# A change to a kernel

A Trainium2 kernel in raw Bass. Each change is traced through the code before it is run; then its result is given, and at the end why.

## The inputs

From the reference program:

~~~python
D_MODEL = 2048
BATCH = 1
SEQ = 256
DEPTH = 1
DILATED_GROUPS = ((128, 1), (512, 4), (2048, 16))
N_ATTN_GROUPS = len(DILATED_GROUPS)
HEADS_PER_GROUP = 4
HEAD_DIM = 128
N_ATTN_HEADS = N_ATTN_GROUPS * HEADS_PER_GROUP
QKV_W = N_ATTN_HEADS * HEAD_DIM
ATTN_OUT = HEADS_PER_GROUP * HEAD_DIM
REL_BUCKETS = 32
REL_MAX_DIST = 2048
D_INNER = 2 * D_MODEL
SSM_HEAD_DIM = 64
SSM_HEADS = D_INNER // SSM_HEAD_DIM
SSM_GROUPS = 8
HEADS_PER_SSM_GROUP = SSM_HEADS // SSM_GROUPS
D_STATE = 128
CONV_K = 4
CHUNK = 128
CONV_DIM = D_INNER + 2 * SSM_GROUPS * D_STATE
D_FF = ((8 * D_MODEL // 3 + 255) // 256) * 256
SPLITS = (QKV_W, QKV_W, QKV_W, D_INNER, CONV_DIM, SSM_HEADS, D_MODEL, D_MODEL)
N_IN = sum(SPLITS)
EPS = 1e-6
BRANCH_WIDTH = D_MODEL // 2
N_BRANCH = 3
PLE_DIM = 256
NORM_EPS = 1e-6
LRU_BLOCK = 64
LRU_BLOCKS = BRANCH_WIDTH // LRU_BLOCK
CONV_WIDTH = 4
LRU_C = 8.0
NSA_HEADS = BRANCH_WIDTH // HEAD_DIM
NSA_KV_HEADS = 2
CMP_BLOCK = 32
CMP_STRIDE = 16
def setup_inputs(seed=0):
    out = dict(first_inputs(seed))
    for name, value in second_inputs(seed + 1).items():
        if name != "x":
            out[name + "_2"] = value
    return out
def setup_inputs(seed=0):
    import zlib
    import numpy as np
    out = dict(_drawn_inputs(seed))
    spreads = {}
    factors = {'b_mod': 3.621,
     'conv_b': 8.0,
     'd_skip': 4.404,
     'ssm_norm_w': 3.161,
     'conv_b_2': 2.744,
     'lru_ba_2': 52.161,
     'lru_bx_2': 22.084,
     'cmp_pos_2': 8.0,
     'nsa_q_gain_2': 8.0,
     'nsa_k_gain_2': 8.0,
     'fox_q_gain_2': 8.0,
     'fox_k_gain_2': 8.0}
    for name, (base, spread) in spreads.items():
        noise = np.random.default_rng([zlib.crc32(name.encode()), seed]).standard_normal(out[name].shape)
        drawn = base * np.exp(spread * noise) if base else spread * noise
        out[name] = jnp.asarray(drawn.astype(out[name].dtype))
    for name, factor in factors.items():
        out[name] = (out[name] * factor).astype(out[name].dtype)
    return out
~~~

## The kernel

This version passes the check below. Parts that the changes do not touch are left out, as marked.

~~~python
from contextlib import ExitStack
import numpy as np
import concourse.bass as bass
from concourse import mybir
F32 = mybir.dt.float32
F32R = mybir.dt.float32r
ALU = mybir.AluOpType
ACT = mybir.ActivationFunctionType
AX = mybir.AxisListType
P = 128
S = 256
D = 2048
DT = D // P
# ... lines 14 to 16 left out
FF_T = 5632 // P
# ... lines 18 to 29 left out
C0, E0 = {}, {}
_c = _e = 0
for _n, _k, _r in PHASES:
    C0[_n], E0[_n] = _c, _e
    _c, _e = _c + _k, _e + _r
CHUNKS = _c
KFO = 11
NFO = 64
# ... lines 38 to 50 left out
def one(i):
    return slice(i, i + 1)
def span(i, n):
    return slice(i, i + n)
def wide(i, n):
    return slice(i * n, i * n + n)
def first_and_second_block(nc, w16, w11, wm, cst_d, onehot, xt, pt, wab, cw2, out):
    ctx = ExitStack()
    with ctx:
        BASE = 16512
        CSTB = BASE + 98304
        W = CSTB + 9216
        def sb(name, shape, offset, dt=F32):
            return nc.alloc_sbuf_tensor_at(name, shape, dt, offset=offset)
# ... lines 65 to 72 stand in the diff
        ones = sb("ones", [P, P], CSTB + 5376)
        modT = sb("modT", [P, 96], CSTB + 5888)
# ... lines 75 to 77 left out
        gain1 = sb("gain1", [P, DT], CSTB + 7552)
# ... lines 79 to 83 left out
        cact = sb("cact", [P, 16], CSTB + 7808)
# ... lines 85 to 87 left out
        rstd = sb("rstd", [P, S], CSTB + 8192)
        def C(name, a=0, n=1):
            return cst[:, CO[name] + a:CO[name] + a + n]
# ... lines 91 to 93 left out
        xT = sb("xT", [P, DT, S], W)
        sqT = sb("sqT", [P, DT, S], W + 16384)
        mraw_a = sb("mraw_a", [P, 4, 4, 512], W + 36864)
        mraw_b = sb("mraw_b", [P, 4, 4, 512], W + 57344)
# ... lines 98 to 105 stand in the diff
        att_lo = sb("att_lo", [P, 4, S], W + 53248, F32R)
        dtr = sb("dtr", [64, S], W + 57344)
# ... lines 108 to 113 left out
        gsr = sb("gsr", [P, 8, S], W + 49152)
# ... lines 115 to 118 left out
        accS = sb("accS", [P, DT, S], W + 32768)
# ... lines 120 to 193 left out
        pw = ctx.enter_context(nc.psum_tensor("pw", [P, 6, 512], F32))
# ... lines 195 to 197 left out
        br_d = nc.dram_tensor("br_d", [4, 3 * 512], F32, kind="Internal").ap()
# ... lines 199 to 206 stand in the diff
        cst_in = sem("cst_in")
        x_in = sem("x_in")
# ... lines 209 to 219 stand in the diff
        rq, rm, rv, rs = sem("rms_squares"), sem("rms_sum"), sem("rms_recip"), sem("rms_root")
        acts_ok = sem("acts_ok")
# ... lines 222 to 237 left out
        ssq_mm, ssq_v, ssq_r, grp = sem("ssq_mm"), sem("ssq_v"), sem("ssq_r"), sem("grp_done")
        gs_st, gs_in = sem("gs_st"), [sem("gs_in0"), sem("gs_in1")]
# ... lines 240 to 252 left out
        POST0, _p = {}, 0
# ... lines 254 to 257 left out
        NMOD1 = 8
# ... lines 259 to 268 left out
        RIDES = {b: [b + 1] for b in range(1, 7)} | {NSA_B + b: [2 * b, 2 * b + 1] for b in range(4)}
# ... lines 270 to 339 stand in the diff
                    sp.wait_ge(out_st, 16 * n)
                sp.dma_start(out[:, n * 4 * S:(n + 1) * 4 * S],
                             x2T[:, 4 * n:4 * n + 4, :].rearrange("p k n -> p (k n)")).then_inc(out_st, 16)
            sp.wait_ge(out_st, 64)
# ... lines 344 to 420 stand in the diff
                        pe.matmul(acc, wh, xl, start=False, stop=False)
                        mm = pe.matmul(acc, wl, xh, start=False, stop=last)
# ... lines 423 to 438 stand in the diff
                        pe.wait_ge(quarter_lo, 4 * n + k // 4 + 1)
                    return acts(k)
                chunk(c, e, rhs)
            def rms(n, src):
# ... lines 443 to 445 left out
                mm.then_inc(rm, 1)
            def rms_summed(n, cols):
                pe.wait_ge(rq, n)
# ... lines 449 to 472 stand in the diff
            def gs_chunk(c):
                chunk(C0["gs"] + c, E0["gs"] + c, acts)
# ... lines 475 to 539 left out
            def group(i, h, gg):
# ... lines 541 to 577 left out
                    mm.then_inc(y_mm, 1)
# ... lines 579 to 592 stand in the diff
                        pe.wait_ge(sm, n)
                    return rhs(k)
                return f
            def ys(k):
                return y_hi[:, k, :], y_lo[:, k, :]
            for h in range(2):
                for i in range(0, 2):
# ... lines 600 to 637 stand in the diff
                        rhs = lambda k, q=q: (hid_hi[:, KFO * q + k, :], hid_lo[:, KFO * q + k, :])
# ... lines 639 to 642 left out
            pe.wait_ge(post, 4 + POST0["fo"])
# ... lines 644 to 647 left out
            def sixteen(ph, rhs=acts, first=None):
                def part(i):
                    for j in range(8):
                        chunk(C0[ph] + j + 8 * i, E0[ph] + j + 8 * i, first if first and i + j == 0 else rhs)
                part(0)
# ... lines 653 to 660 stand in the diff
                        pe.wait_ge(evac, eh - 1)
                        for m in range(ms):
                            for k in range(kts):
# ... lines 664 to 672 stand in the diff
                    pe.wait_ge(acts_ok, n)
# ... lines 674 to 701 left out
            def head_sum(n, cols=512):
# ... lines 703 to 707 left out
                src = hq_[:, n % 2, :] if cols == 512 else kcs[:, 0, :]
# ... lines 709 to 718 left out
            for c in range(20):
# ... lines 720 to 725 left out
                if c - 2 in NSA_N:
                    head_sum(NSA_N.index(c - 2))
            pe.wait_ge(kp_ok, 1)
# ... lines 729 to 741 stand in the diff
                    mm.then_inc(used, 1)
            pe.wait_ge(evac, E0["cmp"] + 2)
# ... lines 744 to 758 left out
            def att_logits(b):
# ... lines 760 to 766 left out
                for r in range(4):
# ... lines 768 to 771 left out
                    kk = (kcT[:, 15 * kv:15 * kv + 15], nk[:, 12 + kv, 0:n], nk[:, 16 + kv, 0:n], fx[:, 8 + h, 0:n])[kind]
# ... lines 773 to 776 left out
            def att_turn(b):
# ... lines 778 to 780 left out
                src = (lg3 if kind == 3 else lg2)[:, b % 2]
# ... lines 782 to 834 left out
            pe.wait_ge(post, 4 + POST0["w2"])
# ... lines 836 to 844 left out
            for i in range(1, 4):
                for j in range(4):
# ... lines 847 to 864 stand in the diff
            def root(n, o, v):
                act.wait_ge(rv, n)
                act.activation(o, v, ACT.Sqrt).then_inc(rs, 1)
# ... lines 868 to 870 left out
            act.activation(cact[:, :], C("c", 0, 16), ACT.Silu).then_inc(cact_ok, 1)
            act.wait_ge(x_in, 16)
            act.activation(sqT[:, :, :], xT[:, :, :], ACT.Square).then_inc(rq, 1)
            for n in range(2):
                act.activation(nudge[:, n:n + 1], C("c", n, 1), ACT.Copy).then_inc(silu_d, 1)
            act.activation(nudge[:, 2:3], C("c"), ACT.Copy).then_inc(s0_ev, 1)
            root(1, rstd[:, :], sqT[:, 0, :])
            def hi_quarter(n, src):
# ... lines 879 to 902 stand in the diff
            act.activation(aneg[0:64, :], C("alog")[0:64, :], ACT.Exp).then_inc(spe, 1)
            act.wait_ge(brow_mm, 1)
            for g in range(3):
                ins = act.activation(brow[:, g, :], pw[0:4, g, :], ACT.Copy)
            ins.then_inc(brow_ev, 1)
# ... lines 908 to 930 left out
            def bias(u):
                j, q = UNITS[u]
                nk = P * (q + 1)
                src = bass.AP(tensor=bw_d.tensor, offset=bw_d.offset + j * P * 1536 + 255 - P * q,
# ... lines 935 to 963 left out
            def group(i, h, gg):
# ... lines 965 to 996 left out
                act.activation(rstd[:, :], cv[:, 0, :], ACT.Sqrt).then_inc(ssq_r, 1)
            def to_tm(ph, j, i, stride, base, c, e, buf, **kw):
                idx = POST0[ph] + base + stride * i
                act.wait_ge(post, idx + 1)
# ... lines 1001 to 1007 stand in the diff
                ph = f"sp{h}"
# ... lines 1009 to 1045 left out
                temps("ga", i + 1, tm, lambda j: ACT.Sigmoid, first=i)
            act.wait_ge(acts_ok, 2)
            act.dma_start(x1[:, :, :], xt).then_inc(x_in, 16)
            temps("wo", 4, tm, lambda j: ACT.Copy)
# ... lines 1050 to 1056 left out
            temps("fi", FF_T // 2, tf, lambda j: ACT.Copy if j % 2 else ACT.Silu)
# ... lines 1058 to 1219 left out
            for c in range(2):
                split_hi(C0["ple"] + c + 1)
                for h in range(2):
                    act.wait_ge(used, 2 * (C0["ple"] + c) + h + 1)
                    for r in range(2):
                        e = E0["ple"] + 4 * c + 2 * h + r
                        m = 8 * c + 4 * h + 2 * r
                        act.activation(eT[:, m:m + 2, :], accp[:, e % 2, :].rearrange("p (m n) -> p m n", m=2), ACT.Copy).then_inc(evac, 1)
            act.wait_ge(evac, E0["pg"])
            act.activation(sqF[:, :, :], eT[:, :, :], ACT.Square).then_inc(rq, 1)
            for j in range(4):
# ... lines 1231 to 1233 left out
                if j == 0:
                    root(5, rstd[:, :], sqF[:, 0, :])
# ... lines 1236 to 1247 stand in the diff
                return dve.tensor_tensor(lo, src, hi.bitcast(F32), ALU.subtract)
            def rms_root(n, ss, v, width, r=None, sems=None):
                r = rstd[:, :] if r is None else r
                sm, sv, sr, tmp, rec = sems
                dve.wait_ge(sm[0], sm[1])
                dve.tensor_scalar(v, ss, 1.0 / width, EPS, ALU.mult, ALU.add)
                dve.drain()
                dve.reciprocal(rec, v).then_inc(sv, 1)
                dve.wait_ge(sr[0], sr[1])
                newton(r, v, tmp)
            def newton(r, v, tmp):
# ... lines 1259 to 1262 left out
                dve.tensor_scalar(tmp, tmp, -0.5, 1.5, ALU.mult, ALU.add)
# ... lines 1264 to 1291 stand in the diff
                dve.wait_ge(spe, n)
# ... lines 1293 to 1307 left out
                dve.drain()
# ... lines 1309 to 1319 stand in the diff
                dve.scalar_tensor_tensor(gain[:, t], modT[:, sc + 4 * m:sc + 4 * m + 4], 1.0, norm[:, t], ALU.add, ALU.mult)
                dve.drain()
                for k in range(4 * m, 4 * m + 4):
# ... lines 1323 to 1353 stand in the diff
            split_lo(38)
# ... lines 1355 to 1363 left out
            dve.tensor_scalar(dts[:, 2, 0:P], dts[:, 1, 0:P], dts[:, 1, P - 1:P], -1.0, ALU.subtract, ALU.mult).then_inc(ac_ok, 1)
# ... lines 1365 to 1412 left out
            def group(i, h, gg):
# ... lines 1414 to 1475 left out
                rms_root(None, pw[:, 5, 0:S], cv[:, 1, :], 512,
                         sems=((ssq_mm, 4 * g + 4), ssq_v, (ssq_r, g + 1), xdd[:, 0:S], cv[:, 0, :]))
# ... lines 1478 to 1480 left out
                dve.drain()
                k = wide(i * 2 + gg, 4)
# ... lines 1483 to 1505 stand in the diff
                    four(0)
                for i in range(first or int(last), n - last):
                    four(i)
                if last:
                    four(n - 1)
            for h in range(2):
                for i in range(0, 2):
                    group(i, h, 0)
                    group(i, h, 1)
# ... lines 1515 to 1521 stand in the diff
                    dve.drain()
# ... lines 1523 to 1527 left out
            for c in range(4):
                split_lo(C0["ap"] + c + 1)
            def gate_a(i, j, s):
                m = one(i * 4 + j)
                if j % 4 == 0:
                    dve.wait_ge(gs_in[j // 4], i * 8 + 16)
                dve.tensor_tensor(accS[:, m, :], accS[:, m, :], gsr[:, j:j + 1, :], ALU.mult)
                dve.tensor_tensor(t2[:, j % 2, :].rearrange("p (a n) -> p a n", a=1), accA[:, m, :], tm[:, s:s + 1, :], ALU.mult).then_inc(post, 1)
                dve.drain()
# ... lines 1537 to 1543 stand in the diff
                m = one(i * 4 + j)
                dve.scalar_tensor_tensor(x1[:, m, :], tm[:, s:s + 1, :], modT[:, one(i * 4 + (32 + j))], x1[:, m, :],
                                         ALU.mult, ALU.add).then_inc(post, 1)
                dve.drain()
                dve.tensor_tensor(sq1[:, 14:15, :], x1[:, m, :], x1[:, m, :], ALU.mult)
                dve.drain()
# ... lines 1550 to 1556 stand in the diff
            for m in range(4):
# ... lines 1558 to 1560 left out
            dve.drain().then_inc(acts_ok, 1)
            def hidden(i, j, s):
                if j % 2:
# ... lines 1564 to 1566 left out
                    dve.drain()
# ... lines 1568 to 1576 stand in the diff
            dve.drain()
            sqt = hf[:, 0:1, :]
            for i in range(0, 8):
                for m in range(2):
# ... lines 1581 to 1583 left out
                    dve.wait_ge(evac, (E0["fo"] + m + 2 * i) + 1)
                    k = one(i * 2 + m)
                    dve.scalar_tensor_tensor(x1r[:, k, :], tf[:, (POST0["fo"] + m) % 2:(POST0["fo"] + m) % 2 + 1, :],
                                             modT[:, one(i * 2 + (80 + m))], x1r[:, k, :], ALU.mult, ALU.add).then_inc(post, 1)
# ... lines 1588 to 1877 left out
    sp = f("w_ssm_proj")[0]
# ... lines 1879 to 1904 left out
    hidden = f("cmp_w1_2")[0].reshape(8, 8, P, 256).transpose(0, 2, 1, 3).reshape(8, 1, P, 16, P)
    chunks += [tiles(w2[:, o2["lx"]]), tiles(w2[:, o2["lg"]]), branch(0), tiles(w2[:, mg[0]]),
               tiles(gates(w2)), tiles(w2[:, o2["q"]]), tiles(w2[:, o2["kv"]]), hidden,
               tiles(w2[:, o2["ng"]]), branch(1), tiles(w2[:, mg[1]]),
               tiles(w2[:, o2["fx"]]), tiles(w2[:, o2["fg"]]), branch(2), tiles(w2[:, mg[2]]),
               tiles(f("w_out_2")[0]),
               f("w_ple_2")[0].reshape(2, P, 2, 8, P).transpose(2, 1, 3, 0, 4).reshape(2, P, 16, P),
               tiles(f("w_ple_gate_2")[0])]
    w16 = np.concatenate([c.reshape(-1, P, 16, P) for c in chunks])
    w11 = np.ascontiguousarray(tiles(f("w_ffn_out")[0], KFO).reshape(NFO, P, KFO, P))
    wm = np.ascontiguousarray(f("w_mod")[0].reshape(4, 4, P, 24, 512).transpose(3, 0, 2, 1, 4))
# ... lines 1916 to 1920 left out
    put("bmod", per_tile(f("b_mod")[0]))
    put("n1", per_tile(f("norm1_w")[0]))
# ... lines 1923 to 1941 left out
    for name, src in (("gnq", "nsa_q_gain_2"), ("gnk", "nsa_k_gain_2"), ("gfq", "fox_q_gain_2"), ("gfk", "fox_k_gain_2")):
# ... lines 1943 to 1961 left out
def kernel(**inputs):
# ... lines 1963 to 1968 left out
    args = [nc.dram_tensor(k, arrays[k].shape, _mybir.dt.float32, kind="ExternalInput").ap() for k in _NAMES]
    args.append(nc.dram_tensor("out_dram", (P, DT * S), _mybir.dt.float32, kind="ExternalOutput").ap())
# ... lines 1971 to 1974 left out
~~~

## The check

Each version is built for the chip and then run in the instruction-level simulator with its race detector on. The run must end, and the outputs must be finite and agree with the reference within bounds. A version can fail by a data race, a semaphore race, a deadlock, NaN or inf, wrong values, a read of memory that it has not written, or a refusal by the build. The simulator fills memory that was never written with NaN and refuses most reads of bytes that still belong to an earlier tile.

## Change 1, to the kernel above

~~~diff
--- before.py
+++ after.py
@@ -65,8 +65,8 @@
         def sem(name):
             return ctx.enter_context(nc.semaphore(name))
         raw = sb("raw", [P, 4, 16, P], BASE)
-        whi = sb("whi", [P, 2, 16, P], BASE + 32768, F32R)
-        wlo = sb("wlo", [P, 2, 16, P], BASE + 49152, F32R)
+        wlo = sb("wlo", [P, 4, 16, P], BASE, F32R)
+        whi = sb("whi", [P, 4, 16, P], BASE + 32768, F32R)
         act_hi = sb("act_hi", [P, DT, S], BASE + 65536, F32R)
         act_lo = sb("act_lo", [P, DT, S], BASE + 81920, F32R)
         cst = sb("cst", [P, NCST], CSTB)
@@ -98,8 +98,7 @@
         mraw_c = sb("mraw_c", [P, 2, 4, 512], W + 73728)
         macc = sb("macc", [P, 512], W + 98304)
         macp = sb("macp", [P, 512], W + 100352)
-        macc1 = sb("macc1", [P, 512], W + 69632)
-        macp1 = sb("macp1", [P, 512], W + 71680)
+        cz = sb("cz", [P, 16, 64], W + 69632)
         qkv = sb("qkv", [P, 36, S], W)
         vnat = sb("vnat", [P, 2, 12, P], W + 36864)
         att_hi = sb("att_hi", [P, 4, S], W + 49152, F32R)
@@ -199,8 +198,7 @@
         bw_d = nc.dram_tensor("bw_d", [4, P, 3 * 512], F32, kind="Internal").ap()
         raw_in = [sem(f"raw_in{i}") for i in range(4)]
         hi_done = sem("hi_done")
-        lo_a = sem("lo_a")
-        lo_b = sem("lo_b")
+        lo_done = sem("lo_done")
         used = sem("used")
         evac = sem("evac")
         post = sem("post")
@@ -209,11 +207,11 @@
         ones_ok = sem("ones_ok")
         mod_in = [sem(f"mod_in{j}") for j in range(4)]
         mod_used = sem("mod_used")
-        modp_used = sem("modp_used")
         quarter = sem("quarter")
         quarter_hi = sem("quarter_hi")
         quarter_lo = sem("quarter_lo")
         cact_ok = sem("cact_ok")
+        cz_ok = sem("cz_ok")
         macc_ok = sem("macc_ok")
         mod_mm = sem("mod_mm")
         mod_ok = sem("mod_ok")
@@ -270,70 +268,54 @@
         CLOSED = [n for n, b in enumerate(BATCH) if b[0] >= 2]
         UNITS = [(j, q) for j in range(4) for q in (1, 0)]
         GS = [[3 + 2 * u, 4 + 2 * u] if u < 5 else [8 + u] for u in range(8)]
+        MORDER = [0, 4, 1, 5, 2, 6, 3, 7] + list(range(8, 24))
+        MSTAGES = [(0, 14, mraw_a, 4), (14, 17, mraw_b, 4), (17, 19, mraw_b, 4), (19, 20, mraw_b, 2), (20, 24, mraw_c, 2)]
+        MACC = (macc, macp)
+        MPIECE = {}
+        for n0, c0, k, per in ((8, 4, 24, 1.25), (14, C0["sp0"] + 4, 12, 1), (17, C0["sp1"] + 4, 8, 1),
+                               (19, C0["wo"] + 2, 4, 2), (20, C0["fi"] + 4, 16, 2)):
+            for i in range(k):
+                MPIECE.setdefault(c0 + int(i * per), []).append(4 * n0 + i)
+        MWAIT = {C0["sp0"] + 3: (grp, 5), C0["sp1"] + 3: (grp, 9), C0["fi"] + 3: (used, 2 * C0["fi"])}
+        MDVE = {c - 2: ms for c, ms in MPIECE.items()}
+        MLAST = {m // 4: c for c, ms in MDVE.items() for m in ms if m % 4 == 3}
+        MSUM = {c + 1: n for n, c in MLAST.items()}
+        MDONE = {c + 2: n for n, c in MLAST.items()}
+        def mod_slot(m):
+            for a, b, buf, ring in MSTAGES:
+                if 4 * a <= m < 4 * b:
+                    return buf[:, (m - 4 * a) % ring]
         block = ctx.enter_context(nc.Block())
         @block.sync
         def _(sp):
             sp.dma_start(cst[:, :], cst_d).then_inc(cst_in, 16)
-            def piece(b, j, ring=4):
-                src = wm[one(b), j].rearrange("a p k n -> p (a k) n")
-                if ring == 4 and b:
-                    sp.wait_ge(modp_used if j == 3 else mod_used, b if j == 3 else b * 3 + (j - 2))
-                elif ring == 2 and j == 1:
-                    sp.wait_ge(modp_used, b)
-                elif ring == 2:
-                    sp.wait_ge(mod_used, b * 3 + (0, 0, 1, 2)[j])
-                buf = (mraw_a, mraw_b, mraw_c)[stage]
-                sp.dma_start(buf[:, j % ring], src).then_inc(mod_in[j], 16)
-            def load(c, src, k=16, free=True):
-                if free:
-                    sp.wait_ge(lo_a, c - 3)
-                    sp.wait_ge(lo_b, c - 3)
-                sp.dma_start(raw[:, c % 4, 0:k, :], src.rearrange("a p k n -> p (a k) n")).then_inc(raw_in[c % 4], 16)
-            stage = 0
-            for b in range(2):
-                for j in (3, 0, 1, 2):
-                    piece(b, j)
-            sp.dma_start(xT[:, :, :], xt).then_inc(x_in, 16)
-            for b in range(2, NMOD1 - 1):
-                for j in (0, 3, 1, 2):
-                    piece(b, j)
-            load(0, w16[0:1], free=False)
-            for j in (3, 0, 1, 2):
-                piece(NMOD1 - 1, j)
-            for j in range(1, 4):
-                load(j, w16[j:j + 1], free=False)
-            def riding(n, c0, b0, js, ring=4):
-                for i in range(0, n):
-                    for j in range(8):
-                        load(c0 + j + 8 * i, w16[one(i * 8 + (c0 + j))])
-                        if j in js:
-                            n = js.index(j)
-                            piece(i + b0, (0, 3, 1, 2)[n] if ring == 4 else n, ring)
-            def plain(a, b, arr=None, off=0, k=16):
-                arr = w16 if arr is None else arr
-                n = (b - a) // 4
-                if n > 0:
-                    for i in range(0, n):
-                        for j in range(4):
-                            load(a + j + 4 * i, arr[one(i * 4 + (a + j - off))], k)
-                for c in range(a + 4 * n, b):
-                    load(c, arr[c - off:c - off + 1], k)
-            riding(4, 4, 8, (0, 1, 2, 3))
-            plain(36, C0["sp0"] + 4)
-            stage = 1
-            for h in range(2):
-                sp.wait_ge(grp, 4 * h + 5)
-                riding(2, C0[f"sp{h}"] + 4, 12 + 2 * h, (0, 1, 2, 3))
-                plain(C0[f"sp{h}"] + 20, C0["sp1"] + 4 if h == 0 else C0["ga"])
-            for n, ph in enumerate(("ga", "wo")):
-                riding(2, C0[ph], 16 + 2 * n, (0, 2, 4, 6), 2)
-            plain(C0["fi"], C0["fi"] + 4)
-            stage = 2
-            sp.wait_ge(used, 2 * C0["fi"])
-            riding(4, C0["fi"] + 4, 20, (0, 2, 4, 6), 2)
-            plain(C0["fi"] + 36, C0["fo"])
-            plain(C0["fo"], C0["fo"] + NFO, w11, C0["fo"], KFO)
-            plain(C0["lx"], CHUNKS, w16, NFO)
+            def piece(m):
+                for a, b, _, ring in MSTAGES:
+                    if 4 * a <= m < 4 * b and m >= 4:
+                        sp.wait_ge(mod_used, max(4 * a, m - ring + 1))
+                b = MORDER[m // 4]
+                sp.dma_start(mod_slot(m), wm[one(b), m % 4].rearrange("a p k n -> p (a k) n")).then_inc(mod_in[m % 4], 16)
+            def load(c):
+                if c >= 4:
+                    sp.wait_ge(used, 2 * (c - 4) + 2)
+                if C0["fo"] <= c < C0["lx"]:
+                    n = c - C0["fo"]
+                    sp.dma_start(raw[:, c % 4, 0:KFO, :], w11[n:n + 1].rearrange("a p k n -> p (a k) n")).then_inc(raw_in[c % 4], 16)
+                else:
+                    n = c if c < C0["fo"] else c - NFO
+                    sp.dma_start(raw[:, c % 4, :, :], w16[n:n + 1].rearrange("a p k n -> p (a k) n")).then_inc(raw_in[c % 4], 16)
+            for m in range(32):
+                if m == 4:
+                    sp.dma_start(xT[:, :, :], xt).then_inc(x_in, 16)
+                if m == 28:
+                    load(0)
+                piece(m)
+            for c in range(1, CHUNKS):
+                load(c)
+                if c in MWAIT:
+                    sp.wait_ge(*MWAIT[c])
+                for m in MPIECE.get(c, ()):
+                    piece(m)
             for n in range(4):
                 sp.wait_ge(out_ok, n + 1)
                 if n:
@@ -344,77 +326,25 @@
         NRUN = CHUNKS
         @block.gpsimd
         def _(pool):
-            def lo(c):
-                pool.wait_ge(hi_done, 2 * c + 1)
-                nc.gpsimd.tensor_tensor(wlo[:, c % 2, 0:8, :], raw[:, c % 4, 0:8, :],
-                                        whi[:, c % 2, 0:8, :].bitcast(F32), ALU.subtract).then_inc(lo_a, 1)
-            def run(a, b):
-                n = (b - a) // 16
-                if n > 0:
-                    for i in range(0, n):
-                        for j in range(16):
-                            lo(a + j + 16 * i)
-                for c in range(a + 16 * n, b):
-                    lo(c)
-            def mod_scale(b, buf, slot=3):
-                pool.wait_ge(mod_in[3], b * 16 + 16)
-                nc.gpsimd.tensor_tensor(buf[:, slot, :, :], buf[:, slot, :, :],
-                                        cact[:, 12:16].rearrange("p (k a) -> p k a", a=1).to_broadcast([P, 4, 512]), ALU.mult)
-                pool.drain()
-            def mod_add(b, buf, slot=3, acc=None, ahead=0):
-                nc.gpsimd.tensor_tensor(buf[:, slot, 0:2, :], buf[:, slot, 0:2, :], buf[:, slot, 2:4, :], ALU.add)
-                pool.drain()
-                if b > ahead:
-                    pool.wait_ge(mod_mm, b - ahead)
-                nc.gpsimd.tensor_tensor((acc or macp)[:, :], buf[:, slot, 0, :], buf[:, slot, 1, :], ALU.add).then_inc(modp_used, 1)
             def lo_quarter(n, src):
                 pool.wait_ge(quarter_hi, n + 1)
                 t = slice(4 * (n % 4), 4 * (n % 4) + 4)
                 nc.gpsimd.tensor_tensor(act_lo[:, t, :], src[:, t, :], act_hi[:, t, :].bitcast(F32), ALU.subtract).then_inc(quarter_lo, 1)
-            pool.wait_ge(cact_ok, 1)
-            for b in range(NMOD1):
-                mod_scale(b, mraw_a)
-                mod_add(b, mraw_a, 3, (macp, macp1)[b % 2], 1)
-                if b == 7:
-                    lo(0)
-                if b >= 5:
-                    lo_quarter(b - 5, xT)
-            lo_quarter(3, xT)
-            def riding(n, c0, b0, j0, buf, slot=3):
-                for i in range(0, n):
-                    for j in range(8):
-                        lo(c0 + 1 + j + 8 * i)
-                        if j == j0:
-                            mod_scale(i + b0, buf, slot)
-                        if j == j0 + 2:
-                            mod_add(i + b0, buf, slot)
-            riding(4, 0, 8, 3, mraw_a)
-            run(33, C0["sp0"] + 1)
-            for h in range(2):
-                pool.wait_ge(grp, 4 * h + 5)
-                riding(2, C0[f"sp{h}"], 12 + 2 * h, 3, mraw_b)
-                run(C0[f"sp{h}"] + 17, C0["sp1"] + 1 if h == 0 else C0["ga"] + 1)
-            for n, ph in enumerate(("ga", "wo")):
-                riding(2, C0[ph], 16 + 2 * n, 4, mraw_b, 1)
             for m in range(4, 8):
                 lo_quarter(m, sq1)
-            run(C0["fi"] + 1, C0["fi"] + 5)
-            riding(4, C0["fi"] + 4, 20, 4, mraw_c, 1)
-            run(C0["fi"] + 37, C0["lx"] + 1)
             for m in range(8, 12):
                 lo_quarter(m, accM)
-            run(C0["lx"] + 1, CHUNKS)
         @block.tensor
         def _(pe):
             def chunk(c, e, rhs, nk=16, start=True, stop=True, n=S):
                 if start and e >= 2:
                     pe.wait_ge(evac, e - 1)
                 acc = accp[:, e % 2, 0:n]
+                pe.wait_ge(lo_done, c + 1)
                 for h in range(2):
-                    pe.wait_ge(lo_b if h else lo_a, c + 1)
                     for k in range(8 * h, min(nk, 8 * h + 8)):
                         xh, xl = rhs(k)
-                        wh, wl = whi[:, c % 2, k, :], wlo[:, c % 2, k, :]
+                        wh, wl = whi[:, c % 4, k, :], wlo[:, c % 4, k, :]
                         first = start and k == 0
                         last = stop and k == nk - 1
                         pe.matmul(acc, wh, xh, start=first, stop=False)
@@ -423,16 +353,22 @@
                     mm.then_inc(used, 1)
             def acts(k):
                 return act_hi[:, k, :], act_lo[:, k, :]
-            def mod_block(b, mc=None, mp=None):
-                pe.wait_ge(macc_ok, b + 1)
-                pe.wait_ge(modp_used, b + 1)
-                mc, mp = mc or macc, mp or macp
-                if b:
-                    pe.wait_ge(mod_ok, b)
+            def mod_block(n):
+                pe.wait_ge(macc_ok, n + 1)
+                if n:
+                    pe.wait_ge(mod_ok, n)
                 for j in range(4):
-                    pe.matmul(pw[:, 5, j:j + 1], mc[:, j * P:(j + 1) * P], ones[:, 0:1], start=True, stop=False)
-                    mm = pe.matmul(pw[:, 5, j:j + 1], mp[:, j * P:(j + 1) * P], ones[:, 0:1], start=False, stop=True)
+                    mm = pe.matmul(pw[:, 5, j:j + 1], MACC[n % 2][:, j * P:(j + 1) * P], ones[:, 0:1], start=True, stop=True)
                 mm.then_inc(mod_mm, 1)
+            def mod_rows(n):
+                if n >= 2:
+                    pe.wait_ge(macc_ok, n - 1)
+                for j in range(4):
+                    pe.wait_ge(mod_in[j], 16 * n + 16)
+                    for k in range(4):
+                        mm = pe.matmul(pw[64 * (k % 2):64 * (k % 2) + 64, n % 2, :], cz[:, 4 * j + k, :], mod_slot(4 * n + j)[:, k, :],
+                                       start=j == 0 and k < 2, stop=j == 3 and k >= 2)
+                    mm.then_inc(mod_used, 1)
             def first_chunk(c, e, n):
                 def rhs(k):
                     if k % 4 == 0:
@@ -449,24 +385,21 @@
                 pe.matmul(pw[:, 4, 0:cols], ones[:, :], ssum[:, :, :].rearrange("p a n -> p (a n)")[:, 0:cols],
                           start=True, stop=True).then_inc(rm, 1)
             pe.wait_ge(ones_ok, 1)
-            for b in range(NMOD1):
-                if b == 2:
+            pe.wait_ge(cz_ok, 1)
+            for n in range(NMOD1):
+                mod_rows(n)
+                if n == 1:
                     rms(1, sqT)
-                mod_block(b, (macc, macc1)[b % 2], (macp, macp1)[b % 2])
+                if n:
+                    mod_block(n - 1)
+            mod_block(NMOD1 - 1)
             first_chunk(0, 0, 0)
-            def qkv_part(i):
-                for j in range(8):
-                    if i or j:
-                        chunk(j + 8 * i, j + 8 * i, acts)
-                    if j == 7:
-                        mod_block(i + 8)
-            qkv_part(0)
-            for i in range(1, 4):
-                qkv_part(i)
-            for c in range(32, 37):
+            for c in range(1, 37):
                 chunk(c, c, acts)
+                if c in MSUM:
+                    mod_block(MSUM[c])
             pe.wait_ge(oneh_in, 16)
-            pe.wait_ge(mod_ok, 12)
+            pe.wait_ge(mod_ok, 14)
             for g in range(3):
                 mm = pe.matmul(pw[0:4, g, :], C("rel", 4 * g, 4)[0:33, :], oneh[0:33, g, :], start=True, stop=True)
             mm.then_inc(brow_mm, 1)
@@ -579,14 +512,11 @@
                 for t in range(4):
                     pe.wait_ge(sq_ok, 4 * g + t + 1)
                     pe.matmul(pw[:, 5, 0:S], ones[:, :], sq[:, :], start=t == 0, stop=t == 3).then_inc(ssq_mm, 1)
-            def eight(ph, b0, rhs, first=None):
-                def part(i):
-                    for j in range(8):
-                        chunk(C0[ph] + j + 8 * i, E0[ph] + j + 8 * i, first if first and i + j == 0 else rhs)
-                    mod_block(i + b0)
-                part(0)
-                for i in range(1, 2):
-                    part(i)
+            def eight(ph, rhs, first=None):
+                for j in range(16):
+                    chunk(C0[ph] + j, E0[ph] + j, first if first and j == 0 else rhs)
+                    if C0[ph] + j in MSUM:
+                        mod_block(MSUM[C0[ph] + j])
             def late(rhs, k0, sm, n):
                 def f(k):
                     if k == k0:
@@ -600,38 +530,31 @@
                     group(i, h, 0)
                     group(i, h, 1)
                 pe.wait_ge(grp, 4 * h + 4)
-                eight(f"sp{h}", 12 + 2 * h, ys, late(ys, 12, grp, 4 * h + 5))
-                pe.wait_ge(mod_ok, 14 + 2 * h)
+                eight(f"sp{h}", ys, late(ys, 12, grp, 4 * h + 5))
+                pe.wait_ge(mod_ok, 17 + 2 * h)
             for c in range(4):
+                pe.wait_ge(lo_done, C0["ap"] + c + 1)
                 for h in range(2):
                     e = E0["ap"] + 2 * c + h
                     pe.wait_ge(evac, e - 1)
-                    pe.wait_ge(lo_b if h else lo_a, C0["ap"] + c + 1)
                     for m in range(2):
                         for k in range(4):
-                            kk, s2 = 8 * h + 4 * m + k, (C0["ap"] + c) % 2
+                            kk, s2 = 8 * h + 4 * m + k, (C0["ap"] + c) % 4
                             acc = accp[:, e % 2, m * S:(m + 1) * S]
                             pe.matmul(acc, whi[:, s2, kk, :], att_hi[:, k, :], start=k == 0, stop=False)
                             pe.matmul(acc, whi[:, s2, kk, :], att_lo[:, k, :], start=False, stop=False)
                             mm = pe.matmul(acc, wlo[:, s2, kk, :], att_hi[:, k, :], start=False, stop=k == 3)
                     mm.then_inc(used, 1)
-            eight("ga", 16, acts)
+            eight("ga", acts)
             merged = lambda k: (mg_hi[:, k, :], mg_lo[:, k, :])
             pe.wait_ge(post, 4 + POST0["wo"])
-            eight("wo", 18, merged, late(merged, 15, acts_ok, 2))
+            eight("wo", merged, late(merged, 15, acts_ok, 2))
             rms_summed(2, S)
             first_chunk(C0["fi"], E0["fi"], 1)
-            for j in range(1, 4):
-                chunk(C0["fi"] + j, E0["fi"] + j, acts)
-            for i in range(0, 4):
-                for j in range(8):
-                    chunk(C0["fi"] + 4 + j + 8 * i, E0["fi"] + 4 + j + 8 * i, acts)
-                mod_block(i + 20)
-            for i in range(3, 2 * FF_T // 12):
-                for j in range(12):
-                    chunk(C0["fi"] + j + 12 * i, E0["fi"] + j + 12 * i, acts)
-            for j in range(2 * FF_T // 12 * 12, 2 * FF_T):
-                chunk(C0["fi"] + j, E0["fi"] + j, acts)
+            for c in range(C0["fi"] + 1, C0["fo"]):
+                chunk(c, E0["fi"] + c - C0["fi"], acts)
+                if c in MSUM:
+                    mod_block(MSUM[c])
             def down(i):
                 for m in range(2):
                     for q in range(4):
@@ -653,8 +576,8 @@
                 for i in range(1, 2):
                     part(i)
             def halves(c, e, rhs, kts, ms=1):
+                pe.wait_ge(lo_done, c + 1)
                 for h in range(2):
-                    pe.wait_ge(lo_b if h else lo_a, c + 1)
                     n = 8 // kts // ms
                     for r in range(n):
                         eh = e + (h * n + r)
@@ -664,9 +587,9 @@
                                 kk = 8 * h + (r * ms + m) * kts + k
                                 xh, xl = rhs(k)
                                 acc = accp[:, eh % 2, m * S:(m + 1) * S]
-                                pe.matmul(acc, whi[:, c % 2, kk, :], xh, start=k == 0, stop=False)
-                                pe.matmul(acc, whi[:, c % 2, kk, :], xl, start=False, stop=False)
-                                mm = pe.matmul(acc, wlo[:, c % 2, kk, :], xh, start=False, stop=k == kts - 1)
+                                pe.matmul(acc, whi[:, c % 4, kk, :], xh, start=k == 0, stop=False)
+                                pe.matmul(acc, whi[:, c % 4, kk, :], xl, start=False, stop=False)
+                                mm = pe.matmul(acc, wlo[:, c % 4, kk, :], xh, start=False, stop=k == kts - 1)
                     mm.then_inc(used, 1)
             def branch(ph, n):
                 if n == 7:
@@ -729,13 +652,13 @@
             for j in range(8):
                 x, c, e = j // 4, C0["cmp"] + j, E0["cmp"] + j // 4
                 acc = accp[0:30, e % 2, 0:256]
+                pe.wait_ge(lo_done, c + 1)
+                if j % 4 == 0:
+                    pe.wait_ge(evac, e - 1)
                 for h in range(2):
-                    pe.wait_ge(lo_b if h else lo_a, c + 1)
-                    if j % 4 == 0 and h == 0:
-                        pe.wait_ge(evac, e - 1)
                     for k in range(4 * h, 4 * h + 4):
                         kk = 8 * (j % 4) + k
-                        wh, wl = (w[:, c % 2, 2 * k:2 * k + 2, :].rearrange("p a n -> p (a n)") for w in (whi, wlo))
+                        wh, wl = (w[:, c % 4, 2 * k:2 * k + 2, :].rearrange("p a n -> p (a n)") for w in (whi, wlo))
                         pe.matmul(acc, kp_hi[:, x, kk, :], wh, start=kk == 0, stop=False)
                         pe.matmul(acc, kp_lo[:, x, kk, :], wh, start=False, stop=False)
                         mm = pe.matmul(acc, kp_hi[:, x, kk, :], wl, start=False, stop=kk == 31)
@@ -847,18 +770,16 @@
                     chunk(C0["pg"] + j + 4 * i, E0["pg"] + j + 4 * i, acts)
         @block.scalar
         def _(act):
-            def hi_half(c, h):
-                if c >= NRUN:
+            def hi(c):
+                if c >= CHUNKS:
                     return
-                if h == 0:
-                    act.wait_ge(raw_in[c % 4], c // 4 * 16 + 16)
-                if c >= 2:
-                    act.wait_ge(used, 2 * c + h - 3)
-                act.activation(whi[:, c % 2, 8 * h:8 * h + 8, :], raw[:, c % 4, 8 * h:8 * h + 8, :],
-                               ACT.Copy).then_inc(hi_done, 1)
+                act.wait_ge(raw_in[c % 4], c // 4 * 16 + 16)
+                if c >= 4:
+                    act.wait_ge(used, 2 * (c - 4) + 2)
+                k = KFO if C0["fo"] <= c < C0["lx"] else 16
+                act.activation(whi[:, c % 4, 0:k, :], raw[:, c % 4, 0:k, :], ACT.Copy).then_inc(hi_done, 1)
             def split_hi(c):
-                hi_half(c, 1)
-                hi_half(c + 1, 0)
+                hi(c + 1)
             def take(c, e, out, func=ACT.Copy, n=S, rows=P, **kw):
                 act.wait_ge(used, 2 * c + 2)
                 act.activation(out, accp[0:rows, e % 2, 0:n], func, **kw).then_inc(evac, 1)
@@ -879,24 +800,22 @@
                 act.wait_ge(quarter, n + 1)
                 t = slice(4 * (n % 4), 4 * (n % 4) + 4)
                 act.activation(act_hi[:, t, :], src[:, t, :], ACT.Copy).then_inc(quarter_hi, 1)
-            hi_quarter(0, xT)
-            hi_quarter(1, xT)
-            hi_half(0, 0)
+            for n in range(NMOD1):
+                act.wait_ge(mod_used, 4 * n + 4)
+                if n >= 2:
+                    act.wait_ge(mod_mm, n - 1)
+                act.activation(MACC[n % 2][:, :], pw[:, n % 2, :], ACT.Copy).then_inc(macc_ok, 1)
+                if n and n % 2 == 0:
+                    hi_quarter(n // 2 - 1, xT)
+            hi(0)
+            hi_quarter(3, xT)
             split_hi(0)
-            hi_quarter(2, xT)
-            hi_quarter(3, xT)
-            def qkv_part(i):
-                for j in range(4):
-                    c = j + 4 * i
-                    split_hi(c + 1)
-                    take(c, c, qkv[:, one(i * 4 + j), :])
-            qkv_part(0)
-            for i in range(1, 9):
-                qkv_part(i)
-            act.wait_ge(mod_ok, 12)
+            for c in range(36):
+                split_hi(c + 1)
+                take(c, c, qkv[:, one(c), :])
+            act.wait_ge(mod_ok, 14)
             act.dma_start(oneh[:, :, :], onehot).then_inc(oneh_in, 16)
             split_hi(37)
-            act.wait_ge(mod_ok, 12)
             take(36, 36, dtr[:, :], ACT.Identity, rows=64, bias=C("dtb")[0:64, :])
             act.wait_ge(spx, 1)
             act.activation(dts[:, 2, :], dts[:, 1, :], ACT.Exp, scale=-1.0).then_inc(spe, 1)
@@ -1001,7 +920,7 @@
                 take(c, e, buf[:, idx % 4, :], **kw)
             for h in range(2):
                 if h:
-                    act.wait_ge(mod_ok, 14)
+                    act.wait_ge(mod_ok, 17)
                 for i in range(0, 2):
                     group(i, h, 0)
                     group(i, h, 1)
@@ -1236,12 +1155,15 @@
             temps("pg", 4, tm2, lambda j: ACT.Sigmoid, last=True, first=1)
         @block.vector
         def _(dve):
+            def lo(c):
+                if c >= CHUNKS:
+                    return
+                dve.wait_ge(hi_done, c + 1)
+                k = KFO if C0["fo"] <= c < C0["lx"] else 16
+                dve.tensor_tensor(wlo[:, c % 4, 0:k, :], raw[:, c % 4, 0:k, :],
+                                  whi[:, c % 4, 0:k, :].bitcast(F32), ALU.subtract).then_inc(lo_done, 1)
             def split_lo(c):
-                if c >= NRUN:
-                    return
-                dve.wait_ge(hi_done, 2 * c + 2)
-                dve.tensor_tensor(wlo[:, c % 2, 8:16, :], raw[:, c % 4, 8:16, :],
-                                  whi[:, c % 2, 8:16, :].bitcast(F32), ALU.subtract).then_inc(lo_b, 1)
+                lo(c + 1)
             def pair(hi, lo, src):
                 dve.tensor_copy(hi, src)
                 dve.drain()
@@ -1264,28 +1186,33 @@
                 dve.drain()
                 dve.tensor_tensor(r, r, tmp, ALU.mult)
                 dve.drain()
-            def mod_piece(b, j, buf, ring=4, acc=None):
-                acc = acc or macc
-                dve.wait_ge(mod_in[j], b * 16 + 16)
+            def mod_piece(m):
+                n, j = m // 4, m % 4
+                acc = MACC[n % 2]
+                src = mod_slot(m)
+                dve.wait_ge(mod_in[j], 16 * n + 16)
                 for k in range(4):
                     a = 4 * j + k
                     if a == 0:
-                        ins = dve.tensor_scalar(acc[:, :], buf[:, 0, 0, :], cact[:, 0:1], None, ALU.mult)
+                        ins = dve.tensor_scalar(acc[:, :], src[:, 0, :], cact[:, 0:1], None, ALU.mult)
                     else:
-                        ins = dve.scalar_tensor_tensor(acc[:, :], buf[:, j % ring, k, :], cact[:, a:a + 1],
-                                                       acc[:, :], ALU.mult, ALU.add)
+                        ins = dve.scalar_tensor_tensor(acc[:, :], src[:, k, :], cact[:, a:a + 1], acc[:, :], ALU.mult, ALU.add)
                     if k < 3:
                         dve.drain()
                 ins.then_inc(mod_used, 1)
-                if j < 2:
+                if j < 3:
                     dve.drain()
                 else:
                     dve.drain().then_inc(macc_ok, 1)
-            def mod_finish(b):
-                dve.wait_ge(mod_mm, b + 1)
-                dve.tensor_tensor(modT[:, wide(b, 4)], pw[:, 5, 0:4],
-                                  C("bmod", 4 * b, 4),
-                                  ALU.add).then_inc(mod_ok, 1)
+            def mod_finish(n):
+                dve.wait_ge(mod_mm, n + 1)
+                b = MORDER[n]
+                dve.tensor_tensor(modT[:, 4 * b:4 * b + 4], pw[:, 5, 0:4], C("bmod", 4 * b, 4), ALU.add).then_inc(mod_ok, 1)
+            def ride(c):
+                for m in MDVE.get(c, ()):
+                    mod_piece(m)
+                if c in MDONE:
+                    mod_finish(MDONE[c])
             def softplus(x, t, o, n, x_ok=None):
                 ax, e, s, s2 = t
                 dve.scalar_tensor_tensor(ax, x, -1.0, x, ALU.mult, ALU.max).then_inc(x_ok or spx, 1)
@@ -1309,11 +1236,14 @@
                 dve.scalar_tensor_tensor(o, e, 2.0, ax, ALU.mult, ALU.add)
                 dve.drain()
             dve.memset(ones[:, :], 1.0).then_inc(ones_ok, 1)
+            dve.memset(cz[:, :, :], 0.0)
+            dve.drain()
             for s_, n in ((post, 4), (cb_ev, 1), (xt_ev, 2), (y_ev, 1), (grp, 1)):
                 for _ in range(n):
                     dve.memset(nudge[:, 4:5], 0.0).then_inc(s_, 1)
                     dve.drain()
             dve.wait_ge(cact_ok, 1)
+            dve.tensor_copy(cz[:, :, 0:1], cact[:, :].rearrange("p (k a) -> p k a", a=1)).then_inc(cz_ok, 1)
             def modulate(m, src, gain, norm, sh, sc):
                 t = slice(4 * m, 4 * m + 4)
                 dve.drain()
@@ -1323,31 +1253,27 @@
                     ins = dve.tensor_scalar(src[:, k, :], src[:, k, :], gain[:, k:k + 1], modT[:, sh + k:sh + k + 1],
                                             ALU.mult, ALU.add)
                 ins.then_inc(quarter, 1)
-            for b in range(NMOD1):
-                for j in range(3):
-                    mod_piece(b, j, mraw_a, 4, (macc, macc1)[b % 2])
-                    if j == 0 and b == 3:
-                        rms_root(1, pw[:, 4, 0:S], sqT[:, 1, :], D, sems=((rm, 1), rv, (rs, 1), sqT[:, 2, :], sqT[:, 0, :]))
-                    if j == 0 and b > 3:
-                        t = slice(4 * b - 16, 4 * b - 12)
-                        dve.tensor_tensor(xT[:, t, :], xT[:, t, :], rstd[:, :].rearrange("p (a n) -> p a n", a=1).to_broadcast([P, 4, S]), ALU.mult)
-                    if j == 1 and b:
-                        mod_finish(b - 1)
-                        if b > 4:
-                            modulate(b - 5, xT, gain1, C("n1", 0, 16), 0, 16)
+            def low_quarter(n, src):
+                dve.wait_ge(quarter_hi, n + 1)
+                t = slice(4 * (n % 4), 4 * (n % 4) + 4)
+                dve.tensor_tensor(act_lo[:, t, :], src[:, t, :], act_hi[:, t, :].bitcast(F32), ALU.subtract).then_inc(quarter_lo, 1)
+            rms_root(1, pw[:, 4, 0:S], sqT[:, 1, :], D, sems=((rm, 1), rv, (rs, 1), sqT[:, 2, :], sqT[:, 0, :]))
+            for m in range(4):
+                dve.tensor_tensor(xT[:, 4 * m:4 * m + 4, :], xT[:, 4 * m:4 * m + 4, :],
+                                  rstd[:, :].rearrange("p (a n) -> p a n", a=1).to_broadcast([P, 4, S]), ALU.mult)
+            for n in range(NMOD1):
+                mod_finish(n)
+                if n % 2:
+                    modulate(n // 2, xT, gain1, C("n1", 0, 16), 0, 16)
+                elif n:
+                    low_quarter(n // 2 - 1, xT)
+            lo(0)
+            low_quarter(3, xT)
+            dve.drain().then_inc(acts_ok, 1)
             split_lo(0)
-            mod_finish(NMOD1 - 1)
-            modulate(3, xT, gain1, C("n1", 0, 16), 0, 16)
-            dve.drain().then_inc(acts_ok, 1)
-            for i in range(0, 4):
-                for j in range(8):
-                    split_lo(j + 1 + 8 * i)
-                    if j in (3, 5, 7):
-                        mod_piece(i + 8, (j - 3) // 2, mraw_a)
-                    if j == 7:
-                        mod_finish(i + 8)
-            for c in range(33, 37):
-                split_lo(c)
+            for c in range(36):
+                split_lo(c + 1)
+                ride(c)
             split_lo(37)
             dve.wait_ge(evac, 37)
             softplus(dtr[:, :], [dts[:, k, :] for k in (1, 2, 3, 4)], dts[:, 0, :], 2)
@@ -1483,23 +1409,18 @@
                 dve.tensor_copy(y_hi[:, k, :], sz[:, :, :])
                 dve.drain()
                 dve.tensor_tensor(y_lo[:, k, :], sz[:, :, :], y_hi[:, k, :].bitcast(F32), ALU.subtract).then_inc(grp, 1)
-            def posts8(ph, b0, f, ring=2, n=2, off=0, buf=None):
-                for i in range(0, n):
-                    for j in range(8):
-                        jj = 4 * off + j
-                        split_lo(C0[ph] + jj + 1 + 8 * i)
-                        late = 3 if ring == 4 else 0
-                        if j - late in (0, 2, 4):
-                            mod_piece(i + b0, (j - late) // 2, buf or mraw_b, ring)
-                        if f is not None:
-                            dve.wait_ge(evac, (E0[ph] + jj + 8 * i) + 1)
-                            f(i * 2 + off, j, (POST0[ph] + jj + 8 * i) % 4)
-                        if j == 7:
-                            mod_finish(i + b0)
+            def posts8(ph, f):
+                for j in range(16):
+                    split_lo(C0[ph] + j + 1)
+                    ride(C0[ph] + j)
+                    if f is not None:
+                        dve.wait_ge(evac, E0[ph] + j + 1)
+                        f(j // 4, j % 4, (POST0[ph] + j) % 4)
             def posts(ph, n, f, last=False, first=0):
                 def four(i):
                     for j in range(4):
                         split_lo(C0[ph] + j + 1 + 4 * i)
+                        ride(C0[ph] + j + 4 * i)
                         dve.wait_ge(evac, (E0[ph] + j + 4 * i) + 1)
                         f(i, j, (POST0[ph] + j + 4 * i) % 4)
                 if last:
@@ -1515,7 +1436,7 @@
                 def add_s(i, j, s):
                     m = one(i * 4 + j)
                     dve.tensor_tensor(accS[:, m, :], accS[:, m, :], tm[:, s:s + 1, :], ALU.add).then_inc(post, 1)
-                posts8(f"sp{h}", 12 + 2 * h, add_s if h else None, 4)
+                posts8(f"sp{h}", add_s if h else None)
                 if h == 0:
                     for n in range(2):
                         dve.memset(ub[:, n, 0:3], 0.0)
@@ -1537,7 +1458,7 @@
                 dve.tensor_tensor(t2[:, j % 2, :].rearrange("p (a n) -> p a n", a=1), t2[:, j % 2, :].rearrange("p (a n) -> p a n", a=1), accS[:, m, :], ALU.add)
                 dve.drain()
                 pair(mg_hi[:, m, :], mg_lo[:, m, :], t2[:, j % 2, :].rearrange("p (a n) -> p a n", a=1))
-            posts8("ga", 16, gate_a)
+            posts8("ga", gate_a)
             dve.drain().then_inc(acts_ok, 1)
             dve.wait_ge(x_in, 32)
             def add_x(i, j, s):
@@ -1550,7 +1471,7 @@
                 dve.tensor_tensor(ssum[:, 0:1, :], ssum[:, 0:1, :], sq1[:, 14:15, :], ALU.add)
             dve.memset(ssum[:, :, :], 0.0)
             dve.drain()
-            posts8("wo", 18, add_x)
+            posts8("wo", add_x)
             dve.drain().then_inc(rq, 1)
             rms_root(2, pw[:, 4, 0:S], xq[:, 1, :], D, sems=((rm, 2), rv, (rs, 2), xq[:, 2, :], xq[:, 0, :]))
             wide_rstd = rstd[:, :].rearrange("p (a n) -> p a n", a=1).to_broadcast([P, 4, S])
@@ -1568,9 +1489,7 @@
                     dve.tensor_copy(hid_hi[:, f, :], o).then_inc(post, 1)
                     dve.drain()
                     dve.tensor_tensor(hid_lo[:, f, :], o, hid_hi[:, f, :].bitcast(F32), ALU.subtract)
-            posts("fi", 1, hidden)
-            posts8("fi", 20, hidden, n=4, off=1, buf=mraw_c)
-            posts("fi", FF_T // 2, hidden, first=9)
+            posts("fi", FF_T // 2, hidden)
             dve.drain().then_inc(acts_ok, 1)
             dve.wait_ge(x1_in, 16)
             dve.memset(ssum[:, :, :], 0.0)
~~~

### Trace

1. Inventory in diff order.
   - `wlo` becomes 4 slots at `BASE`, aliasing `raw`; `whi` becomes 4 slots at `BASE + 32768`.
   - `cz` replaces `macc1`/`macp1` at `W + 69632`.
   - `lo_done` replaces `lo_a`/`lo_b`; `cz_ok` is added and `modp_used` goes.
   - New tables: `MORDER`, `MSTAGES`, `MPIECE`, `MSUM`, `MDONE`, `MWAIT`.
   - SP `piece`/`load` are rewritten. Pool loses the weight split and the modulation work.
   - PE gains `mod_rows` in `pw` banks 0 and 1, `mod_block` loses the `mp` half, and `whi`/`wlo` are indexed `c % 4`.
   - ACT gains `hi(c)` and evacuation into `MACC`. DVE gains `lo`, `ride`, `low_quarter`.
   - `posts8` is rewritten; its callers are `sp0`, `sp1`, `ga`, `wo`. `fi` now goes through `posts`.

2. Aliasing of `raw` and `wlo`. Each is 4·16·128·4 = 32768 bytes a partition, so `wlo` covers `raw` exactly, and `whi` ends at `BASE + 65536`, where `act_hi` starts. Can `lo(c)` destroy `raw` before ACT reads it? `dve.wait_ge(hi_done, c + 1)` prevents that. Can `load(c)` overwrite `wlo` of chunk c−4 while PE reads? `sp.wait_ge(used, 2 * (c - 4) + 2)` covers both halves: load(4) waits for 2, load(7) for 8. `hi(c)` has the same guard for `whi`. The DVE subtraction works in place element for element, on identical addresses.

3. Split order. ACT runs hi(0), hi(1), then hi(c+2) for c = 0..35, up to hi(37), then hi(38). DVE runs lo(0), lo(1), lo(2)..lo(37), lo(38). The orders match. hi(c+2) needs chunk c−2 consumed, which ACT's previous `take` calls already allow. No cycle there.

4. `mod_rows`. Output is 64 partitions × 512 fp32, one bank. k even goes to partitions 0–63, k odd to 64–127, each with its start flag only at j = 0. The Trainium skill's page on PSUM clears written bits per bank and quadrant, so the two column halves are independent groups. `cz` is zero except column 0, so only rows 0 and 64 hold sums; `mod_block` adds all 128 rows with `ones`. `cz` is memset, drained, filled, then `cz_ok` is raised. At n ≥ 2, `pe.wait_ge(macc_ok, n - 1)` ensures ACT has read the bank.

5. Prefix cycle? DVE's `rms_root` needs `rm`, from PE after mod_rows(1), which needs only pieces 0..7. ACT's root follows, then evacuations. At n = 2 ACT raises macc_ok 3, then awaits quarter 1, from mod_finish(1), from mod_block(1), needing macc_ok 2: present. At n = 6 quarter 3 needs mod_finish(5), satisfied likewise. `modulate(0)` follows n = 1, when `MORDER` has filled blocks 0 and 4. It closes.

6. Ride tables. n = 8..13: the last piece m = 55 loads at chunk 4 + int(28.75) = 32, DVE at 30, sum at 31, finish at 32, all inside the 36 trips. sp0: loads +4..+15, DVE +2..+13, finish of n = 16 at +15, inside 16. sp1 finishes n = 18 at +11; wo finishes n = 19 at +8; fi finishes n = 23 at +34. The waits `mod_ok` 14, 17, 19 match. Ring reuse: m = 32 waits mod_used 29, so slot 0 of piece 28 is free. A new stage m = 56 waits for 56. `mod_used` passes from PE (32) to DVE only after mod_mm 8, so its increments are ordered.

7. `posts8` callers. Before, for the callers `sp0`, `sp1`, `ga`, `wo`, `f(i * 2 + off, j, ...)` ran i in 0..1 and j in 0..7, so their callbacks saw first argument 0 or 2 and j up to 7. Now the call is `f(j // 4, j % 4, (POST0[ph] + j) % 4)`: first argument 0..3, second 0..3. Does every callback depend only on 4·i + j?
   - `add_s`: `m = one(i * 4 + j)`; tile 13 was (2, 5), now (3, 1), both 13. Same.
   - `add_x`: m and `modT[:, one(i * 4 + (32 + j))]` both use the sum. Same.
   - `gate_a`: m uses the sum, but `dve.wait_ge(gs_in[j // 4], i * 8 + 16)` and `gsr[:, j:j + 1, :]` use i and j apart.

8. Run `gate_a` under the old arguments. (0,0): gs_in[0] ≥ 16. (0,4): gs_in[1] ≥ 16. (2,0): gs_in[0] ≥ 32. (2,4): gs_in[1] ≥ 32. So two 16-increment loads per semaphore, and gsr slots 0–3 and 4–7 alternate over four quarters of 16 tiles.

9. Run it under the new arguments. `j // 4` is always 0.
   - (0,0): gs_in[0] ≥ 16, slots 0–3: right.
   - (1,0): gs_in[0] ≥ 24, slots 0–3, where quarter 1 sits in slots 4–7 under gs_in[1]. Only the second load on gs_in[0] passes 16, so this either waits for it and multiplies by the third quarter, or stalls.
   - (2,0): gs_in[0] ≥ 32, met by the second load.
   - (3,0): gs_in[0] ≥ 40. Is there a third load on gs_in[0]? The issuing lines are left out and no printed hunk changes them; 16 tiles in quarters of four over two semaphores give 2 · 16 = 32 on each. 40 is not reached.

10. Is `gate_a` itself adapted? Its definition is printed as unchanged, and the hunk around it alters only the call `posts8("ga", gate_a)`. So the mismatch stands. DVE halts at tile 12 of `ga`; no further `post`, `lo_done` or `acts_ok` follows. PE then lacks `lo_done` and SP lacks `used`, so the run stops.

11. Remaining places. `hidden` through `posts("fi", 22, ...)` covers 88 chunks in the existing (i, j) form. `quarter_lo` passes from DVE to Pool only after quarter_hi 5, ordered behind DVE's own work. PSUM banks 0 and 1 are reused for `brow` after mod_ok 14.

12. Forecast. The weight ring and modulation pipeline hold. The fault is the changed argument convention into `gate_a`: wrong gate tiles for quarter 1 on the way, then a wait for 40 on a semaphore that ends at 32. Wrong values would never be compared, as the run does not end. A hang is expected first; a race on the partial 24 is the lesser possibility.

Verdict before the run: it deadlocks (chance of passing: 4 in 100).

### Result

The version failed with a semaphore race.

~~~text
SemaphoreRace: DVE (I-34868) waits for semaphore $175 gs_in0 >= 24, which can be met part-way through Activation (I-30361) (incremented it to 32): on hardware the wait may pass before all of it has landed.
~~~

## Trying a fix

Step 9 found this fault: DVE's wait `gs_in0 >= 24` is its (1,0) call of `gate_a`, and the Activation increment to 32 is its second load on `gs_in[0]`. `posts8` must pass 0 or 2 with j up to 7; `add_s` and `add_x` accept either form.

~~~diff
--- before.py
+++ after.py
@@ -1416,5 +1416,5 @@
                     if f is not None:
                         dve.wait_ge(evac, E0[ph] + j + 1)
-                        f(j // 4, j % 4, (POST0[ph] + j) % 4)
+                        f(j // 8 * 2, j % 8, (POST0[ph] + j) % 4)
             def posts(ph, n, f, last=False, first=0):
                 def four(i):
~~~

The sixteen calls again give (0, 0..7) and (2, 0..7), so `gate_a` waits for 16 and 32 on each semaphore and reads `gsr` slots 0 to 7 in turn. The tile number 4·i + j is unchanged everywhere. No buffer or count is added. The remaining risk is a hidden fault in the later phases, where the four-slot weight ring and the `fi` rides have not yet been confirmed. Chance of passing: 84 in 100.

The patched version passed the check.

The pass confirms that restoring the old argument pairs cures the fault; the patched version was not run on a chip. The patch gives up only the new (0..3, 0..3) form of the calls and adds no wait. The try's "`posts8` must pass 0 or 2" is too strong: `gate_a` could be mended instead, taking semaphore and `gsr` slots from the quarter i. No run tested the diff's other hunks alone.

## Why change 1 failed

The Trainium skill's page "DMA: Bandwidth & Descriptors" gives the rule: a DMA's engines finish independently and each posts its own +1, so only the full 16 means that all data landed. A wait between two multiples of 16 can pass on a chip with part of the load missing. Before the change i was only 0 or 2 in `gate_a`, so `i * 8 + 16` was always a multiple of 16.

The trace in hindsight. Steps 7 to 9 reached the cause, including the wait for 24; step 10's halt at tile 12 was not what stopped the run, and the ranking in step 12 was wrong. Step 9 said of the wait for 24 that "this either waits for it and multiplies by the third quarter, or stalls", which leaves out that 24 can be met part-way through the second load. Step 12 called a race on "the partial 24" the lesser possibility, though the wait at i = 1 comes two quarters before the wait at i = 3 and the check runs with its race detector on.

The lines that load `gsr` are left out, and the try rests on them. The printed loads such as `act.dma_start(x1[:, :, :], xt).then_inc(x_in, 16)` add 16 each, and the old waits on `gs_in` were 16 and 32, so 24 could be expected to fall inside a load; the message's "incremented it to 32" agrees. The wait for 40 was not reached; by the count of 32 it would likely hang. The patched version has no such wait, since its largest is 32. The wrong slots named in step 9 are also repaired, because j runs to 7 again.

To carry over. When a loop helper changes the (i, j) it passes to callbacks, recompute every callback expression that uses i and j apart; where each load adds 16, a wait that is no longer a multiple of 16 is a semaphore race if a load that the waiting engine does not yet know to have landed can carry the count past it, and a hang if no load does.
